# A change to a kernel

A Trainium2 kernel in raw Bass. Each change is traced through the code before it is run; then its result is given, and at the end why.

## The inputs

From the reference program:

~~~python
D_MODEL = 1024
BATCH = 1
SEQ = 128
DEPTH = 2
DEC_BATCH = 1
DEC_SEQ = 512
PAST_LEN = 128
GRID_W = 64
NA_HEADS = 8
NA_HEAD_DIM = 64
NA_WIN_H = 8
NA_WIN_W = 16
ML_HEADS = 4
ML_HEAD_DIM = 128
ML_CHUNK = 128
CONV_WIDTH = 3
D_FF = 2816
N_MOD = 9
EPS = 1e-6
ATTN_QBLOCK = 128
N_AB = (DEPTH + 1) // 2
N_C = DEPTH // 2
NA_WIDTH = NA_HEADS * NA_HEAD_DIM
ML_WIDTH = ML_HEADS * ML_HEAD_DIM
AB_IN = 3 * NA_WIDTH + 4 * ML_WIDTH + 4 * ML_HEADS
AB_OUT = NA_WIDTH + ML_WIDTH
AB_SPLITS = (NA_WIDTH, 2 * NA_WIDTH, 3 * NA_WIDTH, 3 * NA_WIDTH + ML_WIDTH, 3 * NA_WIDTH + 2 * ML_WIDTH, 3 * NA_WIDTH + 3 * ML_WIDTH, 3 * NA_WIDTH + 4 * ML_WIDTH)
SC_WIDTH = D_MODEL
kernel_name = 'hybrid_dit_natten_mlstm_shortconv_step'
_drawn_inputs = setup_inputs
def setup_inputs(seed: int = 0) -> dict:
    key = jax.random.key(seed)
    ks = jax.random.split(key, 24)
    f32 = jnp.float32
    D = D_MODEL
    nrm = lambda k, shape, s: jax.random.normal(k, shape, f32) * s
    ig_b = nrm(ks[17], (N_AB, 2, 1, ML_HEADS), 0.1)
    fg_b = 3.0 + 3.0 * jax.random.uniform(ks[18], (N_AB, 2, 1, ML_HEADS), f32)
    return {
        'x_prompt': nrm(ks[0], (BATCH, SEQ, D), 1.0),
        'x_sample': nrm(ks[1], (DEC_BATCH, DEC_SEQ, D), 1.0),
        'cache_k': nrm(ks[2], (DEC_BATCH, N_AB, NA_HEADS, PAST_LEN, NA_HEAD_DIM), 1.0),
        'cache_v': nrm(ks[3], (DEC_BATCH, N_AB, NA_HEADS, PAST_LEN, NA_HEAD_DIM), 1.0),
        'state_C': nrm(ks[4], (DEC_BATCH, N_AB, 2, ML_HEADS, ML_HEAD_DIM, ML_HEAD_DIM), 0.3),
        'state_n': nrm(ks[5], (DEC_BATCH, N_AB, 2, ML_HEADS, ML_HEAD_DIM), 0.3),
        'state_m': nrm(ks[6], (DEC_BATCH, N_AB, 2, ML_HEADS), 1.0),
        'c': nrm(ks[7], (DEC_BATCH, D), 1.0),
        'c_ctx': nrm(ks[8], (D,), 1.0),
        'ada_w': nrm(ks[9], (DEPTH, D, N_MOD * D), 0.5 * D ** -0.5),
        'ada_b': nrm(ks[10], (DEPTH, N_MOD * D), 0.1),
        'norm_g': 1.0 + nrm(ks[11], (DEPTH, 3, 2, D), 0.05),
        'ffn_w13': nrm(ks[12], (DEPTH, 2, D, 2 * D_FF), D ** -0.5),
        'ffn_w2': nrm(ks[13], (DEPTH, 2, D_FF, D), D_FF ** -0.5),
        'ab_w_in': nrm(ks[14], (N_AB, D, AB_IN), D ** -0.5),
        'ab_w_out': nrm(ks[15], (N_AB, AB_OUT, D), AB_OUT ** -0.5),
        'na_rpb': nrm(ks[16], (N_AB, NA_HEADS, 2 * NA_WIN_H - 1, 2 * NA_WIN_W - 1), 0.1),
        'ml_gate_b': jnp.concatenate([ig_b, fg_b], axis=2).reshape(N_AB, 4, ML_HEADS),
        'ml_hnorm': 1.0 + nrm(ks[19], (N_AB, ML_WIDTH), 0.05),
        'sc_w_in': nrm(ks[20], (N_C, D, 3 * SC_WIDTH), D ** -0.5),
        'sc_conv_w': nrm(ks[21], (N_C, CONV_WIDTH, SC_WIDTH), CONV_WIDTH ** -0.5),
        'sc_conv_b': nrm(ks[22], (N_C, SC_WIDTH), 0.02),
        'sc_w_out': nrm(ks[23], (N_C, SC_WIDTH, D), SC_WIDTH ** -0.5),
    }
def setup_inputs(seed=0):
    import zlib
    import numpy as np
    out = dict(_drawn_inputs(seed))
    spreads = {}
    factors = {'na_rpb': 37.588, 'ml_hnorm': 15.331, 'sc_conv_b': 8.0, 'cache_k': 6.852, 'cache_v': 5.73}
    for name, (base, spread) in spreads.items():
        noise = np.random.default_rng([zlib.crc32(name.encode()), seed]).standard_normal(out[name].shape)
        drawn = base * np.exp(spread * noise) if base else spread * noise
        out[name] = jnp.asarray(drawn.astype(out[name].dtype))
    for name, factor in factors.items():
        out[name] = (out[name] * factor).astype(out[name].dtype)
    return out
~~~

## The kernel

This version passes the check below. Parts that the changes do not touch are left out, as marked.

~~~python
from contextlib import ExitStack, contextmanager
import concourse.bass as bass
from concourse import mybir
F32 = mybir.dt.float32
F32R = mybir.dt.float32r
ALU = mybir.AluOpType
ACT = mybir.ActivationFunctionType
AX = mybir.AxisListType
P = 128
D = 1024
LAT, CTX = 512, 128
TOK = LAT + CTX
NT = TOK // P
CT = LAT // P
KD = D // P
HT = TOK // 2
FF = 2816
HF = FF // P // 2
# ... lines 19 to 27 left out
MLH, MLD = 4, 128
# ... lines 29 to 50 left out
HELD = {HF: HF - 4, KD: KD - 4}
FFN_IN, FFN_OUT = 2 * HF, 2 * HF
AB_UNITS = (AB_IN - NG) // P
# ... lines 54 to 63 left out
    def link(self, ins):
        self.n += 1
        ins.then_inc(self.sem, 1)
        self.eng.wait_ge(self.sem, self.n + self.off)
# ... lines 68 to 82 left out
def need(eng, sem, n):
    if not isinstance(n, int) or n > 0:
        eng.wait_ge(sem, n)
# ... lines 86 to 93 left out
def build(nc, x_prompt, x_sample, cache_k, cache_v, state_C, state_n, state_m, c, c_ctx, ada_w,
# ... lines 95 to 98 left out
    with ctx:
        sb = lambda name, shape, dt=F32: ctx.enter_context(nc.sbuf_tensor(name, shape, dt))
        sem = lambda name: ctx.enter_context(nc.semaphore(name))
        at = lambda name, shape, off, dt=F32: nc.alloc_sbuf_tensor_at(name, shape, dt, offset=off)
# ... lines 103 to 106 left out
        def take(name, shape, dt=F32):
# ... lines 108 to 116 left out
        X = take("x", [P, NT, D])
# ... lines 118 to 126 left out
        ut = take("u_tmp", [P, TOK])
        ident = take("ident", [P, P])
        sel = take("sel", [SQ + MLH, MLH, P])
        mlmask = take("mlmask", [P, 2, P])
# ... lines 131 to 141 left out
        hnorm = take("hnorm", [P, MLH])
# ... lines 143 to 148 left out
        ecol = take("e_cols", [P, 2, 2, NT, MLH])
        mpb = take("m_prev_b", [P, MLH, 2, NT])
        arena = o
# ... lines 152 to 170 left out
        held_hi, held_lo, held_raw = [], [], []
        for i in range(3):
# ... lines 173 to 175 left out
            held_raw.append(at(f"held_raw{i}", [P, 4, P], z + 2048)[:])
        assert held_at + 3 * 4096 <= end
        for i, (name, t) in enumerate([(name, t) for name in ("hT_hi", "hT_lo") for t in (NT - 2, NT - 1)]):
            tok = slice(t * P, (t + 1) * P)
# ... lines 180 to 185 stand in the diff
        a1 = arena + 20 * TOK * 4
        va = at("va_tok", [P, 9, NAH * NAD], a1)
        a2 = a1 + 9 * NAH * NAD * 4
        kmt = at("km_tok", [P, NT, MLH, MLD], a2)
# ... lines 190 to 200 left out
        hsum = at("h_sum", [P, NT, MLH, MLD], pt0)
# ... lines 202 to 216 left out
        half = KD // 2 * TOK * 4
        Wx = at("decay", [P, 2, MLH, P], hh + half)
        wi = at("w_inter", [P, 2, MLH, P], hh + half + 4096)
        htmp = at("h_tmp", [P, MLH, MLD], hh + half + 8192)
# ... lines 221 to 223 left out
        hssq = at("h_ssq", [P, NT * MLH], hl + half + 8192 + 480)
        hms = at("h_ms", [P, NT * MLH], hl + half + 8192 + 576)
        hr = at("h_r", [P, NT * MLH], hl + half + 8192 + 672)
        den = at("den", [P, 2, MLH], hl + half + 8192 + 768)
        vw = at("v_weighted", [P, 2, MLH, MLD + 1], p1)
        Cs = at("C_state", [P, 2, MLH, MLD + 1], p1 + 2 * 2080)
        PS = ctx.enter_context(nc.psum_tensor("psum", [P, 8, 512], F32))
        pair = lambda b: PS[:, b:b + 2, :]
        IN = [pair(0), pair(2)]
# ... lines 233 to 239 left out
        modd = nc.dram_tensor("modulation", (2, 2, NMOD), F32, kind="Internal").ap()
        biasd = nc.dram_tensor("bias_rep", (NAH * DR, QW, PADW), F32, kind="Internal").ap()
# ... lines 242 to 244 left out
        act_ready, out_ready, out_evac = sem("act_ready"), sem("out_ready"), sem("out_evac")
        out_last = sem("out_last")
# ... lines 247 to 249 left out
        held_loaded = [sem(f"held_loaded{i}") for i in range(HELD[HF])]
        held_hi_ok, held_lo_ok = sem("held_hi_ok"), sem("held_lo_ok")
# ... lines 252 to 258 left out
        ada_loaded = [sem("ada_loaded0"), sem("ada_loaded1")]
        ada_used = [sem("ada_used0"), sem("ada_used1")]
# ... lines 261 to 274 left out
        aT_done, aT_evac = sem("aT_done"), sem("aT_evac")
# ... lines 276 to 280 left out
        ml_rm, ml_x, ml_w, ml_wi, ml_qk, ml_st, ml_qs, ml_vw, ml_num, ml_c, ml_h, ml_cs = (sem(n) for n in (
            "ml_rm", "ml_x", "ml_w", "ml_wi", "ml_qk", "ml_st", "ml_qs", "ml_vw", "ml_num", "ml_c", "ml_h", "ml_cs"))
        ones_ok, st_out = sem("ones_ok"), sem("st_out")
        h_ssq_ok, h_r_ok, h_n_ok, hT2_done, hT2_evac = (sem(n) for n in (
# ... lines 285 to 287 left out
        ev, oe, ar, jb, bt, hb = Evacs(), 0, 0, 0, 0, 0
        for s, kind in enumerate(SUBS):
            b = UB[s]
            if kind == "ffn":
# ... lines 292 to 298 stand in the diff
                    jb += ph[-1]["jobs"] + ph[-1]["late"]
                    bt += 1 if ph[-1]["jobs"] else 0
                    jcol = ph[-1]["col"] + (ph[-1]["jobs"] + ph[-1]["late"]) * JW
                    b += FFN_IN + FFN_OUT - HELD[HF] * h
                    oe += 2 * NT
# ... lines 304 to 310 stand in the diff
                iv = ev.phase(b, SC_IN)
                ph = [dict(nin=b, iv=iv, iv_end=list(ev.n), nout=b + SC_IN, oe=oe, ar=ar, k=KD, held=HELD[KD])]
                oe += 2 * NT
                ar += KD
# ... lines 315 to 318 left out
        def inv(ph, n):
            first = ph["nin"] + ((n - ph["nin"]) % 2)
            return ph["iv"][n % 2] + (n - first) // 2 + 1
        def out_units(ph):
# ... lines 323 to 328 stand in the diff
        early = lambda s: plan[s - 1][-1]["k"] == HF
        half_of = lambda u: slice(4 * (u // 2 % 2), 4 * (u // 2 % 2) + 4)
        OR = lambda ph, d, t: (ph["oe"] // NT + d) * (NT - 1) + t + 1
        CB = 8
# ... lines 333 to 344 left out
        ML_STEPS = [(0, 0), (1, 3), (0, 1), (1, 2), (0, 2), (1, 1), (0, 3), (1, 0), (0, CT), (1, CT)]
# ... lines 346 to 352 left out
        def _(sp):
# ... lines 354 to 390 left out
            def load_bias(ph):
                J = ph["jobs"] + ph["late"]
# ... lines 393 to 395 left out
            def store_rows(ph):
                J = ph["jobs"] + ph["late"]
# ... lines 398 to 400 left out
            def load_cols(s):
                l, j = s // 3, s % 3
                for kind in range(2):
                    src = bass.AP(modd.tensor, modd[l, 0, (3 * j + kind) * D:].offset, [[KD, P], [NMOD, 2], [1, KD]])
                    dma(mcol[:, s % 2, kind], src).then_inc(cols_loaded, 16)
                dma(gpre[:, s % 2, :], norm_g[l, j, 0].rearrange("(p k) -> p k", k=KD)).then_inc(cols_loaded, 16)
            def load_gate(s):
# ... lines 408 to 410 left out
                src = bass.AP(modd.tensor, modd[l, 0, (3 * j + 2) * D:].offset, [[0, P], [NMOD, 2], [1, D]])
                dma(G[:], src).then_inc(gate_loaded, 16)
                dma(gpost[:], bass.AP(norm_g.tensor, norm_g[l, j, 1].offset, [[0, P], [1, D]])).then_inc(gate_loaded, 16)
            def load_in(w, nb, off, count, colof, stride, ph=None, done=None):
# ... lines 415 to 420 left out
                jobs = ph is not None and ph["jobs"]
                if nb:
                    body(1)
                if done is not None:
# ... lines 425 to 430 stand in the diff
                with sp.Fori(3 if jobs else 2, count + 1) as i:
# ... lines 432 to 440 stand in the diff
                    sp.wait_ge(w_lo_ok, n - 1)
                    dma(raw[:, n % 2, 0:4, :].rearrange("p a b -> p (a b)"),
                        w[row0 + k * P:row0 + (k + 1) * P, d * 512:(d + 1) * 512]).then_inc(w_loaded[n % 2], 16)
                    z, r = divmod(u, 3)
# ... lines 445 to 454 stand in the diff
                for ph in plan[s]:
                    nb = ph["nin"]
                    if kind == "ffn":
                        c0 = ph["half"] * HF * P
                        load_in(ffn_w13[l, f], nb, 0, HF, [FF + c0, c0], P, ph, done)
                        done = ph if ph["jobs"] else None
                        if ph["half"] == 1:
                            sp.wait_ge(mod_stored, 16 * ph["bt"])
# ... lines 463 to 474 left out
                    else:
                        def bias_head(h):
                            if h:
                                sp.wait_ge(bias_ok, h)
                            for b in range(2):
                                for r in range(ROWS):
                                    at0 = (h * DR + ROWS - 1 - r) * QW * PADW + b * CB * (PADW - 1) + QW - 1
                                    src = bass.AP(biasd.tensor, at0, [[PADW - 1, CB], [QW * PADW, ROWS], [1, XW]])
# ... lines 483 to 526 left out
                        sp.wait_ge(w_lo_ok, n - 1)
                        dma(raw[:, n % 2, 0:4, :].rearrange("p a b -> p (a b)"), ab_w_out[0][0:P, 0:512]).then_inc(w_loaded[n % 2], 16)
                        sp.wait_ge(kv_done, 32)
                        sp.wait_ge(na_ok, len(NA_ITEMS))
                        sp.wait_ge(aT_done, 4)
# ... lines 532 to 537 stand in the diff
                            dma(new_n[0, 0, dr].rearrange("h (p a) -> p h a", a=1), Cs[:, dr, :, MLD:MLD + 1], **slow).then_inc(st_out, 16)
                        sp.wait_ge(st_out, 16 * 6)
                        sp.wait_ge(ml_h, len(ML_STEPS))
# ... lines 541 to 547 stand in the diff
                dma(dst, X[:, t, :]).then_inc(y_stored, 16)
            sp.wait_ge(y_stored, 16 * NT)
        @block.tensor
        def _(pe):
# ... lines 552 to 566 left out
            def sum_jobs(ph):
                J = ph["jobs"] + ph["late"]
# ... lines 569 to 620 left out
            def in_unit(ph, r, i, per, width=P):
# ... lines 622 to 625 left out
                for k in range(KD):
                    hi, lo = w_hi[:, p, k, 0:width], w_lo[:, p, k, 0:width]
                    for a, b in ((hi, hT_hi), (hi, hT_lo), (lo, hT_hi)):
                        for h in range(2):
# ... lines 630 to 636 stand in the diff
                def weights(d, k, bank, t, begin, end):
                    tok = slice(t * P, (t + 1) * P)
                    if (d, k) in of:
                        u = of[d, k]
# ... lines 641 to 647 stand in the diff
                    if d == 0:
                        if t == 0:
                            pe.wait_ge(out_evac, ph["oe"])
# ... lines 651 to 656 stand in the diff
                            pe.wait_ge(in_evac[1], ph["iv_end"][1])
                        if t >= 3:
                            pe.wait_ge(out_evac, ph["oe"] + t - 2)
                for u, (d, k) in enumerate(units):
                    if held and d == 1:
                        continue
                    pe.wait_ge(w_lo_ok, ph["nout"] + u + 1)
                    if d == 0:
                        pe.wait_ge(act_ready, ph["ar"] + k + 1)
# ... lines 666 to 672 stand in the diff
                        if k == K - 1 and t < NT - 1:
                            last.then_inc(out_ready, 1)
                    last.then_inc(pe_unit, 1)
                if not held:
# ... lines 677 to 698 left out
            def mixing(ph):
# ... lines 700 to 830 left out
                def front(q):
                    dr, cc = ML_STEPS[q]
                    if q < 2:
                        pe.wait_ge(aT_evac, 4)
                        pe.wait_ge(M_moved, 32)
                    else:
                        pe.wait_ge(ml_x, q - 1)
                        pe.wait_ge(ml_wi, q - 1)
                    for h in range(MLH):
                        last = mm(PS[:, q % 2, h * P:(h + 1) * P], sel[dr * SQ:dr * SQ + MLH, h, :], Mdir[dr * SQ:dr * SQ + MLH, cc * P:(cc + 1) * P], start=True, stop=True)
                    last.then_inc(ml_rm, 1)
                    if q >= 2:
                        pe.wait_ge(ml_st, q - 1)
                    for h in range(MLH):
                        last = mm(PS[:, 2 + q % 2, h * P:(h + 1) * P], FT[:, 12 + h, cc * P:(cc + 1) * P], FT[:, 8 + h, cc * P:(cc + 1) * P], start=True, stop=True)
                    last.then_inc(ml_qk, 1)
                def back(q):
                    dr, cc = ML_STEPS[q]
                    inter = cc < CT
                    pe.wait_ge(ml_st, q + 1)
                    pe.wait_ge(ml_qs, min(q + 1, 8))
                    if q:
                        pe.wait_ge(ml_h, q)
                    else:
                        pe.wait_ge(col_ok, 2)
                        pe.wait_ge(st_loaded, 64)
                        pe.wait_ge(ones_ok, 2)
                    if q >= 2 and inter:
                        pe.wait_ge(ml_cs, q - 1)
                    for h in range(MLH):
                        o_ = PS[:, 4 + h // 2, (h % 2) * 256:(h % 2) * 256 + MLD + 1]
                        last = mm(o_, STs[:, q % 2, h, :], vmt[:, cc, h, :], start=True, stop=not inter)
                        if inter:
                            last = mm(o_, qs[:, q % 2, h, :], Cs[:, dr, h, :], start=False, stop=True)
                    last.then_inc(ml_num, 1)
                    if q in NEEDS_STATE:
                        j = NEEDS_STATE.index(q)
                        pe.wait_ge(ml_vw, j + 1)
                        if j:
                            pe.wait_ge(ml_cs, j)
# ... lines 871 to 887 stand in the diff
                turn_x(0, t)
            for s, kind in enumerate(SUBS):
# ... lines 890 to 892 left out
                for z, ph in enumerate(plan[s]):
# ... lines 894 to 902 left out
                    elif kind == "sc":
# ... lines 904 to 906 left out
                            for r in range(6):
                                in_unit(ph, r, i, 6)
# ... lines 909 to 915 stand in the diff
            act.wait_ge(s_c, 32)
            A(csil[:], ccol[:], ACT.Silu).then_inc(csil_ok, 1)
            def split(n, i=0, per=0, shape=None, u=0):
                act.wait_ge(w_loaded[n % 2], (n // 2 + 1 + i * (per // 2)) * 16)
                need(act, pe_unit, (n - 3 if u >= 2 else n - 1) + i * per if shape != "first" else n - 2)
                src, dst = raw[:, n % 2], w_hi[:, n % 2]
                if shape == "out":
                    src, dst = src[:, 0:4, :], dst[:, half_of(u), :]
# ... lines 924 to 932 stand in the diff
                done = (ssq_half, ssq_post)[d]
                if d:
                    act.wait_ge(*((ssq_post, NT * s + t) if t else (ssq_half, NT * (s + 1))))
                elif t:
                    act.wait_ge(ssq_half, NT * s + t)
                src = ub[:] if d else part[:, t, 0:512]
                A(junk[:, 0:512], src, ACT.Square, scale=D ** -0.5, accum_out=ssq[:, d, t:t + 1]).then_inc(done, 1)
# ... lines 940 to 947 left out
            def modulate(s, t, ks=range(KD)):
# ... lines 949 to 952 left out
                for k in ks:
                    last = A(h_mod[:, k, tok], TR(s, t)[:, k, :], ACT.Identity,
                             scale=mcol[:, s % 2, 1, cond(t), k:k + 1], bias=mcol[:, s % 2, 0, cond(t), k:k + 1])
# ... lines 956 to 968 left out
            def boundary(s):
# ... lines 970 to 993 left out
                        if q == NT - 1:
                            modulate(s, 3, range(6, KD))
# ... lines 996 to 1005 stand in the diff
                if not final:
                    split(ph["nout"] + len(units))
            def ffn_in(ph):
                nb = ph["nin"]
# ... lines 1010 to 1038 left out
            def mixing(ph):
# ... lines 1040 to 1101 left out
                for u in range(NU):
# ... lines 1103 to 1119 left out
                    if u == 9:
                        act.wait_ge(r_m, 1)
                        A(emrow[:], mrw[:], ACT.Exp, scale=-1.0).then_inc(r_em, 1)
                    if u == 10:
                        act.wait_ge(kc_done, 1)
                        A(kcT[:].rearrange("p a b -> p (a b)"), PS[:, 6, :], ACT.Copy).then_inc(kc_evac, 1)
                attention_hi(3, NU - 2)
# ... lines 1127 to 1145 stand in the diff
                for ph in plan[s]:
                    if kind == "ffn":
                        ffn_in(ph)
                    elif kind == "sc":
# ... lines 1150 to 1155 left out
        def _(pool):
            own = Steps(pool, s_pool)
# ... lines 1158 to 1179 left out
            for s, kind in enumerate(SUBS):
# ... lines 1181 to 1187 left out
                if kind == "ab":
# ... lines 1189 to 1194 left out
                    for h in range(NAH):
# ... lines 1196 to 1199 left out
                        for kind in range(3):
                            mask = namask[:, kind, None, :].to_broadcast([P, ROWS // 2, KW])
                            for a in range(2):
# ... lines 1203 to 1209 stand in the diff
                        c4 = slice(whole[n] * MLH, (whole[n] + 1) * MLH)
                        rsqrt(hr[:, c4], hms[:, c4], hssq[:, c4], MLH, 1.0 / MLD).then_inc(h_r_ok, 1)
                    for q, (dr, cc) in enumerate(ML_STEPS):
                        edge = P - 1 if dr == 0 else 0
                        if cc < CT:
                            pool.wait_ge(ml_wi, q + 1)
                            if q >= 2:
                                pool.wait_ge(ml_num, q - 1)
                            pool.tensor_tensor(qs[:, q % 2], FT[:, 8:12, cc * P:(cc + 1) * P], wi[:, q % 2], ALU.mult).then_inc(ml_qs, 1)
                        if q in NEEDS_STATE:
                            pool.wait_ge(ml_w, q + 1)
                            if nv >= 2:
                                pool.wait_ge(ml_c, nv - 1)
# ... lines 1223 to 1232 stand in the diff
            for t in range(NT):
                post_r(len(SUBS) - 1, t)
        @block.vector
        def _(dve):
            own = Steps(dve, s_dve)
# ... lines 1238 to 1242 left out
            def job_half(ph, q, h, i=0):
# ... lines 1244 to 1247 left out
                for k in range(KD // 2):
                    for cd in range(2):
# ... lines 1250 to 1255 left out
                        else:
                            ins = V.scalar_tensor_tensor(acc[:, cd, :], w, col, acc[:, cd, :], ALU.mult, ALU.add)
# ... lines 1258 to 1265 left out
            def job_rows(ph):
# ... lines 1267 to 1270 left out
                V.tensor_tensor(mrow[0:n], PS[0:n, MODSUM, 0:2 * SQ].rearrange("p (a b) -> p a b", a=2),
                                adab[0:n, None, :].to_broadcast([n, 2, SQ]), ALU.add).then_inc(mrow_ok, 1)
            def split(n, i=0, per=0, shape=None, u=0):
                dve.wait_ge(w_hi_ok, n + 1 + i * per)
                a, b, d_ = raw[:, n % 2], w_hi[:, n % 2], w_lo[:, n % 2]
                if shape == "out":
                    a, b, d_ = a[:, 0:4, :], b[:, half_of(u), :], d_[:, half_of(u), :]
# ... lines 1278 to 1286 stand in the diff
                    own.link(V.tensor_copy(mcol[:, 0].rearrange("p a c k -> p a k c"), PS[:, 0, 0:4 * KD].rearrange("p (a k c) -> p a k c", a=2, c=2)))
                dve.wait_ge(cols_loaded, 16 + 48 * s)
                m = mcol[:, s % 2, 1]
                g = gpre[:, s % 2, None, :].to_broadcast([P, 2, KD])
                V.scalar_tensor_tensor(m, m, 1.0, g, ALU.add, ALU.mult).then_inc(cols_ready, 1)
            def gate_tile(s):
                dve.wait_ge(gate_loaded, 32 * (s + 1))
                w = 1.0 if s % 3 == 1 else 0.5
                V.scalar_tensor_tensor(G[:], G[:], w, gpost[:, None, :].to_broadcast([P, 2, D]), ALU.mult, ALU.mult).then_inc(gate_ready, 1)
# ... lines 1296 to 1378 left out
            def out_phase(s, ph):
                K, jobs, late = ph["k"], ph.get("jobs", 0), ph.get("late", 0)
# ... lines 1381 to 1396 stand in the diff
                        job_rows(ph)
                if final and s + 1 < len(SUBS):
                    scale_cols(s + 1)
                if not final:
                    split(ph["nout"] + 2 * K)
                    for t in range(NT):
                        evac(ph, 1, t)
# ... lines 1404 to 1406 left out
            def ffn_pair(ph, i, last):
# ... lines 1408 to 1421 left out
                if isinstance(i, int):
                    hi, lo = act_hi[:, i, :], act_lo[:, i, :]
# ... lines 1424 to 1468 left out
            def mixing(ph):
# ... lines 1470 to 1553 left out
                for u in range(NU):
# ... lines 1555 to 1585 left out
                    if u in AT_UNIT:
                        attention_lo(AT_UNIT[u], u - 1)
                    if u == 14:
# ... lines 1589 to 1594 stand in the diff
                    dve.wait_ge(ml_rm, q + 1)
# ... lines 1596 to 1625 stand in the diff
                        dve.wait_ge(ml_c, j + 1)
                        dve.wait_ge(ml_wi, q + 1)
                        cu = pair(6).rearrange("p a (b c) -> p (a b) c", b=2)[:, :, 0:MLD + 1]
                        if cc < CT:
                            for h in range(MLH):
                                last = V.scalar_tensor_tensor(Cs[:, dr, h, :], Cs[:, dr, h, :], wi[:, q % 2, h, edge:edge + 1], cu[:, h, :], ALU.mult, ALU.add)
                        else:
# ... lines 1633 to 1668 stand in the diff
            for s, kind in enumerate(SUBS):
                boundary(s) if s else opening()
# ... lines 1671 to 1679 left out
NEEDS_STATE = [0, 1, 2, 3, 4, 5, 8, 9]
# ... lines 1681 to 1685 left out
def constants():
    import numpy as np
    ident = np.eye(P, dtype=np.float32)
# ... lines 1689 to 1692 left out
    mlmask = np.stack([np.where(s <= t, 0.0, BIG), np.where(s >= t, 0.0, BIG)], axis=1).astype(np.float32)
# ... lines 1694 to 1697 left out
def kernel(**inputs):
# ... lines 1699 to 1706 left out
    for name, a in data.items():
        arrays[f"in_{name}_dram"] = a
        args.append(nc.dram_tensor(f"in_{name}_dram", a.shape, _mybir.dt.from_np(a.dtype), kind="ExternalInput").ap())
    for i, shape in enumerate(_OUTS):
        args.append(nc.dram_tensor(f"out_{i}_dram", shape, _mybir.dt.float32, kind="ExternalOutput").ap())
# ... lines 1712 to 1714 left out
~~~

## The check

Each version is built for the chip and then run in the instruction-level simulator with its race detector on. The run must end, and the outputs must be finite and agree with the reference within bounds. A version can fail by a data race, a semaphore race, a deadlock, NaN or inf, wrong values, a read of memory that it has not written, or a refusal by the build. The simulator fills memory that was never written with NaN and refuses most reads of bytes that still belong to an earlier tile.

## Change 1, to the kernel above

~~~diff
--- before.py
+++ after.py
@@ -180,6 +180,12 @@
             held_hi.append(at(f"held_hi{3 + i}", [P, KD, TOK], where[name], F32R)[:, 0:4, tok])
             held_lo.append(at(f"held_lo{3 + i}", [P, KD, TOK], where[name], F32R)[:, 4:8, tok])
             held_raw.append(at(f"held_raw{3 + i}", [P, KD, TOK], where[name])[:, 4:8, tok])
+        held_ab = []
+        for i in range(HELD[KD]):
+            z = arena + 20 * TOK * 4 + i * 4096
+            held_ab.append((at(f"held_ab_hi{i}", [P, 4, P], z, F32R)[:], at(f"held_ab_lo{i}", [P, 4, P], z + 2048, F32R)[:],
+                            at(f"held_ab_raw{i}", [P, 4, P], z + 2048)[:]))
+        held_of = lambda ph, i: held_ab[i] if ph.get("ab") else (held_hi[i], held_lo[i], held_raw[i])
         FT = at("featT", [P, 20, TOK], arena)
         mix = at("mix_act", [P, 2, 2, 4, TOK], arena, F32R)
         slot_at = lambda i: arena + i * TOK * 4
@@ -292,7 +298,7 @@
                 ph = []
                 for h in range(2):
                     iv = ev.phase(b, FFN_IN)
-                    ph.append(dict(nin=b, iv=iv, iv_end=list(ev.n), nout=b + FFN_IN, oe=oe, ar=ar, k=HF, half=h, held=HELD[HF] * h,
+                    ph.append(dict(sub=s, nin=b, iv=iv, iv_end=list(ev.n), nout=b + FFN_IN, oe=oe, ar=ar, k=HF, half=h, held=HELD[HF] * h,
                                    jobs=JOBS[s][2][h] if s in JOBS else 0, late=JOBS[s][3][h] if s in JOBS else 0, jb=jb,
                                    layer=JOBS[s][0] if s in JOBS else 0, col=jcol if h else (JOBS[s][1] if s in JOBS else 0)))
                     ph[-1]["bt"] = bt
@@ -304,7 +310,7 @@
                     ar += HF
             elif kind == "ab":
                 iv = ev.phase(b, AB_UNITS + 1)
-                ph = [dict(nin=b, iv=iv, iv_end=list(ev.n), nout=b + AB_UNITS + 1, oe=oe, ar=ar, k=KD, held=HELD[KD])]
+                ph = [dict(nin=b, iv=iv, iv_end=list(ev.n), nout=b + AB_UNITS + 1, oe=oe, ar=ar, k=KD, held=HELD[KD], ab=True)]
                 oe += 2 * NT
                 ar += KD
             else:
@@ -323,6 +329,8 @@
             K, H = ph["k"], ph["held"]
             return [(d, k) for d in range(2) for k in range(K) if not (d == 1 and k < H)]
         LOAD_HELD = {HF: (3, 6, 9, 9, 10, 10, 11), KD: (3, 4, 5, 6)}
+        SPLIT_HELD = {HF: (5, 8, 11, 11, 12, 12, 13), KD: (6, 7, 8, 9)}
+        AB_SPLIT = 6
         def held_at(ph, u):
             return [i for i in range(ph["held"]) if LOAD_HELD[ph["k"]][i] == u]
         HM = lambda s, t: (NT + 1) * s + t + 1
@@ -425,6 +433,7 @@
                     store_rows(done)
                 if jobs:
                     load_bias(ph)
+                    need(sp, out_last, 0 if ph["half"] else ph["sub"])
                     load_job(ph, 0)
                     body(2)
                     load_job(ph, 1)
@@ -432,9 +441,9 @@
                     body(i)
                     if jobs:
                         load_job(ph, -1, i)
-            def load_out(s, w, row0, ph, u0=0):
+            def load_out(s, w, row0, ph, u0=0, u1=99):
                 for u, (d, k) in enumerate(out_units(ph)):
-                    if u < u0:
+                    if not u0 <= u < u1:
                         continue
                     n = ph["nout"] + u
                     jobs, late = ph.get("jobs", 0), ph.get("late", 0)
@@ -445,10 +454,10 @@
                     if r < 2 and z < late:
                         load_job(ph, jobs + z, parts=(r,))
                     for i in held_at(ph, u):
-                        if i == 0:
+                        if i == 0 and not ph.get("ab"):
                             sp.wait_ge(act_ready, ph["ar"] + ph["k"])
                             sp.wait_ge(pe_unit, ph["nout"])
-                        dma(held_raw[i], w[row0 + i * P:row0 + (i + 1) * P, 512:D].rearrange("p (a b) -> p a b", b=P)).then_inc(held_loaded[i], 16)
+                        dma(held_of(ph, i)[2], w[row0 + i * P:row0 + (i + 1) * P, 512:D].rearrange("p (a b) -> p a b", b=P)).then_inc(held_loaded[i], 16)
             done = None
             for s, kind in enumerate(SUBS):
                 l, f = s // 3, s % 3 // 2
@@ -532,6 +541,7 @@
                         for dr in range(2):
                             dma(Cs[:, dr, :, 0:MLD], state_C[0, 0, dr].rearrange("h p e -> p h e")).then_inc(st_loaded, 16)
                             dma(Cs[:, dr, :, MLD:MLD + 1], state_n[0, 0, dr].rearrange("h (p a) -> p h a", a=1), **slow).then_inc(st_loaded, 16)
+                        load_out(s, ab_w_out[0], 0, ph, 1, AB_SPLIT)
                         for dr in range(2):
                             sp.wait_ge(ml_cs, 7 + dr)
                             dma(new_C[0, 0, dr].rearrange("h p e -> p h e"), Cs[:, dr, :, 0:MLD]).then_inc(st_out, 16)
@@ -541,7 +551,7 @@
                         sp.wait_ge(mod_stored, 32)
                         load_gate(s)
                         load_cols(s + 1)
-                        load_out(s, ab_w_out[0], 0, ph, 1)
+                        load_out(s, ab_w_out[0], 0, ph, AB_SPLIT)
             for t in range(NT):
                 sp.wait_ge(x_new, NT * len(SUBS) - NT + t + 1)
                 dst = ys[:, t, :] if t < CT else yp[:, 0, :]
@@ -630,7 +640,7 @@
                             last = mm(IN[p][0:width, h, 0:HT], a, b[:, k, h * HT:(h + 1) * HT],
                                       start=(k == 0 and a is hi and b is hT_hi), stop=(k == KD - 1 and a is lo))
                 last.then_inc(pe_unit, 1)
-            def out_phase(s, ph, a_hi, a_lo):
+            def out_phase(s, ph, a_hi, a_lo, turns=None):
                 K, units = ph["k"], out_units(ph)
                 held = ph["held"]
                 of = {dk: u for u, dk in enumerate(units)}
@@ -641,7 +651,7 @@
                         p = (ph["nout"] + u) % 2
                         b_hi, b_lo = (z[:, p, half_of(u), :] for z in (w_hi, w_lo))
                     else:
-                        b_hi, b_lo = held_hi[k], held_lo[k]
+                        b_hi, b_lo = held_of(ph, k)[0:2]
                     out = PS[:, bank, :].rearrange("p (a b) -> p a b", b=P)
                     return three(out, a_hi(k)[:, tok], a_lo(k)[:, tok], b_hi, b_lo, begin, end)
                 def bank_free(d, t):
@@ -651,6 +661,14 @@
                             need(pe, mrow_ok, ph.get("bt", 0))
                         if t == NT - 1:
                             pe.wait_ge(in_evac[0], ph["iv_end"][0])
+                        if ph.get("ab"):
+                            if t == NT - 1:
+                                pe.wait_ge(ml_x, len(ML_STEPS) - 1)
+                                pe.wait_ge(ml_wi, len(ML_STEPS) - 1)
+                            elif t < 2:
+                                pe.wait_ge(ml_h, len(ML_STEPS))
+                            else:
+                                pe.wait_ge(ml_cs, len(NEEDS_STATE))
                     else:
                         if t == 0:
                             pe.wait_ge(in_evac[0], ph["iv_end"][0])
@@ -666,7 +684,9 @@
                     elif k == 2 and ph.get("jobs"):
                         pe.wait_ge(out_evac, ph["oe"] + NT)
                         sum_jobs(ph)
-                    for t in range(NT):
+                    if turns is not None and d == 0 and k == 3:
+                        turns()
+                    for t in ((NT - 1, 0, 1, 2, 3) if ph.get("ab") and k == 0 else range(NT)):
                         if k == 0:
                             bank_free(d, t)
                         last = weights(d, k, OUT[d][t], t, k == 0, k == K - 1)
@@ -871,17 +891,24 @@
                         for h in range(MLH):
                             last = mm(PS[:, 6 + h // 2, (h % 2) * 256:(h % 2) * 256 + MLD + 1], kmt[:, cc, h, :], vw[:, j % 2, h, :], start=True, stop=True)
                         last.then_inc(ml_c, 1)
-                for q in range(len(ML_STEPS) + 1):
-                    if q < len(ML_STEPS):
-                        front(q)
-                    if q:
-                        back(q - 1)
+                front(0)
+                front(1)
+                for q in range(len(ML_STEPS)):
+                    if q + 2 < len(ML_STEPS):
+                        front(q + 2)
+                    back(q)
+            def turn_heads():
                 pe.wait_ge(h_n_ok, NT)
+                pe.wait_ge(ml_x, len(ML_STEPS))
+                pe.wait_ge(ml_wi, len(ML_STEPS))
+                pe.wait_ge(ml_st, len(ML_STEPS))
+                for h in range(MLH):
+                    nc.tensor.transpose(PS[:, 3, h * P:(h + 1) * P], hsum[:, CT, h, :], ident[:])
                 for h in range(MLH):
                     if h >= 2:
                         pe.wait_ge(hT2_evac, h - 1)
-                    for t in range(NT):
-                        last = nc.tensor.transpose(PS[:, 2 * (h % 2) + t // 4, (t % 4) * P:(t % 4 + 1) * P], hsum[:, t, h, :], ident[:])
+                    for t in range(CT):
+                        last = nc.tensor.transpose(PS[:, 1 + h % 2, t * P:(t + 1) * P], hsum[:, t, h, :], ident[:])
                     last.then_inc(hT2_done, 1)
             ACT_HI, ACT_LO = lambda k: act_hi[:, k, :], lambda k: act_lo[:, k, :]
             for t in range(NT):
@@ -909,7 +936,7 @@
                         out_phase(s, ph, ACT_HI, ACT_LO)
                     else:
                         mixing(ph)
-                        out_phase(s, ph, lambda k: mix[:, k // 4, 0, k % 4, :], lambda k: mix[:, k // 4, 1, k % 4, :])
+                        out_phase(s, ph, lambda k: mix[:, k // 4, 0, k % 4, :], lambda k: mix[:, k // 4, 1, k % 4, :], turn_heads)
         @block.scalar
         def _(act):
             A = nc.scalar.activation
@@ -924,9 +951,9 @@
                 elif shape == "gates":
                     src, dst = src[:, :, 0:NG], dst[:, :, 0:NG]
                 A(dst, src, ACT.Copy).then_inc(w_hi_ok, 1)
-            def split_held(s, i):
+            def split_held(s, ph, i):
                 act.wait_ge(held_loaded[i], 16 * held_use(s, i))
-                A(held_hi[i], held_raw[i], ACT.Copy).then_inc(held_hi_ok, 1)
+                A(held_of(ph, i)[0], held_of(ph, i)[2], ACT.Copy).then_inc(held_hi_ok, 1)
             def square_out(s, d, t):
                 ph = plan[s][-1]
                 act.wait_ge(out_evac, ph["oe"] + d * NT + t + 1)
@@ -996,10 +1023,11 @@
                 modulate(s, NT - 1)
             def out_splits(s, ph, final):
                 K, units = ph["k"], out_units(ph)
-                for u in range(1, len(units)):
+                for u in range(AB_SPLIT if ph.get("ab") else 1, len(units)):
                     split(ph["nout"] + u, shape="out", u=u)
-                    for i in (i for i in range(ph["held"]) if min(LOAD_HELD[K][i] + 2, len(units) - 1) == u):
-                        split_held(s, i)
+                    for i in range(ph["held"]):
+                        if SPLIT_HELD[K][i] == u:
+                            split_held(s, ph, i)
                 if final:
                     for t in range(NT):
                         square_out(s, 0, t)
@@ -1127,19 +1155,34 @@
                 act.wait_ge(in_evac[0], ph["iv_end"][0])
                 act.wait_ge(in_evac[1], ph["iv_end"][1])
                 A(FT[:, 16:20, :], FT[:, 16:20, :], ACT.Sigmoid).then_inc(om_ok, 1)
+                whole = [z[1] for q, z in enumerate(ML_STEPS) if z[1] in [y[1] for y in ML_STEPS[:q]]]
+                whole_at = [q for q, z in enumerate(ML_STEPS) if z[1] in [y[1] for y in ML_STEPS[:q]]]
+                def head_squares(n):
+                    act.wait_ge(ml_h, whole_at[n] + 1)
+                    if n:
+                        act.wait_ge(h_ssq_ok, n)
+                    c4 = whole[n] * MLH
+                    for h in range(MLH):
+                        last = A(htmp[:, h, :], hsum[:, whole[n], h, :], ACT.Square, accum_out=hssq[:, c4 + h:c4 + h + 1])
+                    last.then_inc(h_ssq_ok, 1)
                 for q, (dr, cc) in enumerate(ML_STEPS):
                     act.wait_ge(ml_x, q + 1)
+                    A(Wx[:, q % 2], Wx[:, q % 2], ACT.Exp, scale=-1.0).then_inc(ml_w, 1)
                     if q == 0:
                         act.wait_ge(col_ok, 2)
                     if q >= 2:
-                        act.wait_ge(ml_h, q - 1)
                         act.wait_ge(ml_qs, min(q - 1, 8))
-                        act.wait_ge(ml_vw, sum(1 for z in NEEDS_STATE if z < q - 1))
                         act.wait_ge(ml_cs, sum(1 for z in NEEDS_STATE if z < q - 1))
                     for h in range(MLH):
                         last = A(wi[:, q % 2, h, :], PS[:, q % 2, h * P:(h + 1) * P], ACT.Exp, scale=-1.0, bias=mpb[:, h, dr, cc:cc + 1])
                     last.then_inc(ml_wi, 1)
-                    A(Wx[:, q % 2], Wx[:, q % 2], ACT.Exp, scale=-1.0).then_inc(ml_w, 1)
+                    if q - 2 in whole_at:
+                        head_squares(whole_at.index(q - 2))
+                    if q in (1, 3, 5):
+                        split(ph["nout"] + (q + 1) // 2, shape="out", u=(q + 1) // 2)
+                head_squares(NT - 1)
+                for u in range(4, AB_SPLIT):
+                    split(ph["nout"] + u, shape="out", u=u)
             split(0)
             for s, kind in enumerate(SUBS):
                 boundary(s) if s else opening()
@@ -1203,7 +1246,8 @@
                                 last = pool.tensor_tensor(T2[:, h % 2, kind, a * P:(a + 1) * P].rearrange("p (b r c) -> p b r c", r=ROWS // 2, c=CB),
                                                           blocks(rawb[:, 4 * a:4 * a + 4, XS[kind]:XS[kind] + KW]), blocks(mask), ALU.add)
                         last.then_inc(bias_ok, 1)
-                    nv, nd = 0, 0
+                    nv = 0
+                    whole_at = [q for q, z in enumerate(ML_STEPS) if z[1] in [y[1] for y in ML_STEPS[:q]]]
                     whole = [z[1] for q, z in enumerate(ML_STEPS) if z[1] in [y[1] for y in ML_STEPS[:q]]]
                     def head_r(n):
                         pool.wait_ge(h_ssq_ok, n + 1)
@@ -1223,10 +1267,8 @@
                             wl = Wx[:, q % 2, :, edge:edge + 1].to_broadcast([P, MLH, MLD + 1])
                             pool.tensor_tensor(vw[:, nv % 2], vmt[:, cc], wl, ALU.mult).then_inc(ml_vw, 1)
                             nv += 1
-                        if cc in [z[1] for z in ML_STEPS[:q]]:
-                            nd += 1
-                            if nd >= 2:
-                                head_r(nd - 2)
+                        if q - 2 in whole_at:
+                            head_r(whole_at.index(q - 2))
                     head_r(NT - 1)
                 for t in range(NT):
                     gate_first_half(s, t)
@@ -1278,9 +1320,10 @@
                 elif shape == "gates":
                     a, b, d_ = (z[:, :, 0:NG] for z in (a, b, d_))
                 V.tensor_tensor(d_, a, b.bitcast(F32), ALU.subtract).then_inc(w_lo_ok, 1)
-            def split_held(s, i):
+            def split_held(s, ph, i):
                 dve.wait_ge(held_hi_ok, plan[s][-1]["hb"] + i + 1)
-                V.tensor_tensor(held_lo[i], held_raw[i], held_hi[i].bitcast(F32), ALU.subtract).then_inc(held_lo_ok, 1)
+                hi, lo, src = held_of(ph, i)
+                V.tensor_tensor(lo, src, hi.bitcast(F32), ALU.subtract).then_inc(held_lo_ok, 1)
             def scale_cols(s):
                 if s == 0:
                     dve.wait_ge(first_mm, PRO + 1)
@@ -1381,16 +1424,19 @@
                 units = out_units(ph)
                 assert 1 + 3 * late < K + 2
                 final = ph is plan[s][-1]
-                for u in range(1, len(units)):
+                for u in range(AB_SPLIT if ph.get("ab") else 1, len(units)):
                     split(ph["nout"] + u, shape="out", u=u)
-                    if final and u == 4:
+                    if final and u == (4 if K == HF else AB_SPLIT):
                         gate_tile(s)
-                    for i in (i for i in range(ph["held"]) if min(LOAD_HELD[K][i] + 2, len(units) - 1) == u):
-                        split_held(s, i)
+                    for i in range(ph["held"]):
+                        if SPLIT_HELD[K][i] == u:
+                            split_held(s, ph, i)
                     z, r = divmod(u - 1, 3)
                     if r < 2 and 0 <= z < late:
                         job_half(ph, jobs + z, r)
                     if u == K + (3 if final else 2):
+                        if ph.get("ab"):
+                            dve.wait_ge(st_out, 16 * 6)
                         for t in range(NT):
                             evac(ph, 0, t)
                     if u == K + 3 and jobs:
@@ -1589,6 +1635,8 @@
                         values(8)
                     tick(ticks(u)[2])
                 attention_lo(3, NU - 2)
+                dve.wait_ge(aT_evac, 4)
+                dve.sem_inc(act_ready, KD // 2)
                 seen = set()
                 def decay(q):
                     dr, cc = ML_STEPS[q]
@@ -1596,30 +1644,32 @@
                     if q >= 2:
                         dve.wait_ge(ml_st, q - 1)
                         dve.wait_ge(ml_vw, sum(1 for z in NEEDS_STATE if z < q - 1))
-                    e = ecol[:, 0, dr, cc, :, None].to_broadcast([P, MLH, P])
                     rm = PS[:, q % 2, :].rearrange("p (h t) -> p h t", h=MLH)
-                    own.link(V.tensor_tensor(Wx[:, q % 2], rm, e, ALU.subtract))
-                    V.tensor_tensor(Wx[:, q % 2], Wx[:, q % 2], mlmask[:, dr, None, :].to_broadcast([P, MLH, P]), ALU.add).then_inc(ml_x, 1)
-                def finish(q):
-                    dr, cc = ML_STEPS[q]
-                    edge = P - 1 if dr == 0 else 0
+                    for h in range(MLH):
+                        last = V.scalar_tensor_tensor(Wx[:, q % 2, h, :], rm[:, h, :], ecol[:, 0, dr, cc, h:h + 1], mlmask[:, dr, :], ALU.subtract, ALU.add)
+                    last.then_inc(ml_x, 1)
+                def score(q):
                     dve.wait_ge(ml_w, q + 1)
                     dve.wait_ge(ml_qk, q + 1)
                     if q >= 2:
                         dve.wait_ge(ml_num, q - 1)
                     V.tensor_tensor(STs[:, q % 2], PS[:, 2 + q % 2, :].rearrange("p (h t) -> p h t", h=MLH), Wx[:, q % 2], ALU.mult).then_inc(ml_st, 1)
+                def finish(q):
+                    dr, cc = ML_STEPS[q]
+                    edge = P - 1 if dr == 0 else 0
                     dve.wait_ge(ml_num, q + 1)
                     num = pair(4).rearrange("p a (b c) -> p (a b) c", b=2)
                     dn = den[:, q % 2, :]
                     own.link(V.tensor_tensor(dn, num[:, :, MLD], ecol[:, 1, dr, cc, :], ALU.max))
                     own.link(V.scalar_tensor_tensor(dn, num[:, :, MLD], -1.0, dn, ALU.mult, ALU.max))
                     own.link(V.reciprocal(dn, dn))
-                    r_ = den[:, q % 2, :, None].to_broadcast([P, MLH, MLD])
                     if cc in seen:
-                        own.link(V.tensor_tensor(htmp[:], num[:, :, 0:MLD], r_, ALU.mult))
-                        V.tensor_tensor(hsum[:, cc], hsum[:, cc], htmp[:], ALU.add).then_inc(ml_h, 1)
+                        for h in range(MLH):
+                            last = V.scalar_tensor_tensor(hsum[:, cc, h, :], num[:, h, 0:MLD], dn[:, h:h + 1], hsum[:, cc, h, :], ALU.mult, ALU.add)
+                        last.then_inc(ml_h, 1)
                     else:
                         seen.add(cc)
+                        r_ = den[:, q % 2, :, None].to_broadcast([P, MLH, MLD])
                         V.tensor_tensor(hsum[:, cc], num[:, :, 0:MLD], r_, ALU.mult).then_inc(ml_h, 1)
                     if q in NEEDS_STATE:
                         j = NEEDS_STATE.index(q)
@@ -1633,36 +1683,38 @@
                             last = V.tensor_copy(Cs[:, dr], cu)
                         last.then_inc(ml_cs, 1)
                 whole = [cc for q, (dr, cc) in enumerate(ML_STEPS) if cc in [z[1] for z in ML_STEPS[:q]]]
-                def head_square(n):
-                    cc = whole[n]
-                    own.link(V.tensor_tensor(htmp[:], hsum[:, cc], hsum[:, cc], ALU.mult))
-                    V.tensor_reduce(hssq[:, cc * MLH:(cc + 1) * MLH], htmp[:], AX.X, ALU.add).then_inc(h_ssq_ok, 1)
                 def head_scale(n):
                     cc = whole[n]
                     dve.wait_ge(h_r_ok, n + 1)
                     r_ = hr[:, cc * MLH:(cc + 1) * MLH, None].to_broadcast([P, MLH, MLD])
                     V.tensor_tensor(hsum[:, cc], hsum[:, cc], r_, ALU.mult).then_inc(h_n_ok, 1)
+                whole_at = [q for q, z in enumerate(ML_STEPS) if z[1] in [y[1] for y in ML_STEPS[:q]]]
                 decay(0)
-                done = 0
+                decay(1)
+                score(0)
                 for q in range(len(ML_STEPS)):
+                    if q + 2 < len(ML_STEPS):
+                        decay(q + 2)
                     if q + 1 < len(ML_STEPS):
-                        decay(q + 1)
+                        score(q + 1)
                     finish(q)
-                    if ML_STEPS[q][1] in [z[1] for z in ML_STEPS[:q]]:
-                        dve.wait_ge(ml_h, q + 1)
-                        head_square(done)
-                        if done:
-                            head_scale(done - 1)
-                        done += 1
-                head_scale(4)
+                    if q - 2 in whole_at:
+                        head_scale(whole_at.index(q - 2))
+                    if q in (1, 3, 5):
+                        split(ph["nout"] + (q + 1) // 2, shape="out", u=(q + 1) // 2)
+                head_scale(NT - 1)
+                for u in range(4, AB_SPLIT):
+                    split(ph["nout"] + u, shape="out", u=u)
                 dve.wait_ge(om_ok, 1)
                 for h in range(MLH):
                     dve.wait_ge(hT2_done, h + 1)
-                    V.scalar_tensor_tensor(ut[:], aT(h), hnorm[:, h:h + 1], FT[:, 16 + h, :], ALU.mult, ALU.mult).then_inc(hT2_evac, 1)
+                    for src, c in ((PS[:, 1 + h % 2, :], slice(0, LAT)), (PS[:, 3, h * P:(h + 1) * P], slice(LAT, TOK))):
+                        last = V.scalar_tensor_tensor(ut[:, c], src, hnorm[:, h:h + 1], FT[:, 16 + h, c], ALU.mult, ALU.mult)
+                    last.then_inc(hT2_evac, 1)
                     dve.wait_ge(hT2_evac, h + 1)
                     own.link(V.tensor_copy(mix[:, 1, 0, h, :], ut[:]))
                     own.link(V.tensor_tensor(mix[:, 1, 1, h, :], ut[:], mix[:, 1, 0, h, :].bitcast(F32), ALU.subtract))
-                dve.sem_inc(act_ready, KD)
+                    dve.sem_inc(act_ready, 1)
             split(0)
             scale_cols(0)
             V.tensor_reduce(quad[:], ident[:].rearrange("p (q c) -> p c q", c=SQ), AX.X, ALU.add).then_inc(quad_ok, 1)
~~~

### Trace

1. Hunks in order.
   - `held_ab`: four 4096-byte sets at `arena + 20*TOK*4`, selected by `held_of`.
   - Plan dicts gain `sub` and `ab`. `SPLIT_HELD` and `AB_SPLIT = 6` are new.
   - SP: wait on `out_last` before job 0; `load_out` cut into 1..5 and 6..11; the i == 0 held waits are skipped for ab.
   - PE: new `bank_free` waits, turns before k = 3, tile 4 first at k = 0, `front` two steps ahead, `turn_heads` on banks 1, 2, 3.
   - ACT: `head_squares`, exp before `wi`, two waits dropped, splits 1..5 inside mixing.
   - Pool: `head_r` at q-2.
   - DVE: `st_out` wait, `act_ready` as 4 + 1×4, fused decay and `hsum`, `score` separated from `finish`, head turn from banks 1/2 and 3.

2. Bytes of `held_ab`. The base is `a1`. Four sets take 16384 bytes. `va_tok` takes 9*512*4 = 18432, and `kmt` starts at `a2` after it, so K for the mLSTM is untouched. Does attention still read `va` when the DMA lands? SP passes `kv_done` 32, `na_ok` at all items and `aT_done` 4 before `load_out(s, ab_w_out[0], 0, ph, 1, AB_SPLIT)`; the first held load is at u = 3. The skipped `act_ready` and `pe_unit` waits protected the old places, the hT one among them. Other names placed at `a1` would be in lines left out.

3. Who reuses that region next? Jobs of the following FFN may load there, and the new `need(sp, out_last, ...)` holds job 0 until earlier out phases end. Could that wait hang? Everything PE needs for the earlier out phase has been issued by SP before this line, so PE advances. The increment of `out_last` is left out; one per held phase would give s for sub s.

4. `SPLIT_HELD`. The old rule for HF, with 22-7 = 15 units, gives min(L+2, 14) = 5,8,11,11,12,12,13, identical to the new tuple. For KD the values move from 5..8 to 6..9 on both ACT and DVE; loads stay at 3..6. With `range(AB_SPLIT, 12)` all four are reached, and `K + 3 = 11` is reached too.

5. Weight slots. Unit u uses `n % 2` and `half_of(u)`, so u and u+4 share one. u=1 waits `pe_unit` nout, u=2 nout-1, u=3 nout; each covers the in unit last using the slot. u=4 and u=5 wait nout+1 and nout+2, meaning out units 0 and 1. Raw has two slots: load u=5 waits `w_lo_ok` nout+4, which is split 3, issued by DVE at q = 5. ACT splits 1, 2, 3 at q = 1, 3, 5, in the same order as DVE.

6. Does step 5 make a circle with PE? PE unit 0 needs `act_ready` ar+1, given by `sem_inc(act_ready, 4)` before the mLSTM; it also needs `ml_h` 10, `ml_cs` 8, `ml_x` and `ml_wi` 9. None waits on splits 4 or 5. Units 0..2 precede `turns()` at k = 3, whose `h_n_ok` 5 is issued by DVE before it waits for splits 4 and 5. SP's u = 6 load waits `w_lo_ok` nout+5, split 4, and `st_out`. The chain moves.

7. The mLSTM pipeline, first trips. DVE runs decay 0, decay 1, score 0, then decay 2, score 1, finish 0. decay 2 wants `ml_rm` 3, from `front(2)`, which wants `ml_x` 1, `ml_wi` 1 and `ml_st` 1: all come from decay 0 and score 0. Then `back(0)` wants `ml_st` 1 and `ml_qs` 1. Finish 0 gets `ml_num` 1.

8. Middle trip q = 6. DVE decay 8 wants `ml_rm` 9, `ml_st` 7 and `ml_vw` 6. `front(8)` wants `ml_x` 7, `ml_wi` 7, `ml_st` 7. ACT's wi 6 wants `ml_qs` 5 and `ml_cs` 5, from finish 4; `head_squares(0)` wants `ml_h` 5, also finish 4. Pool runs qs 6 on `ml_num` 5, then `head_r(0)`. DVE `head_scale(0)` comes after finish 6. Last trip q = 9: no more fronts, score 9 was issued at trip 8, finish 9 gives `ml_h` 10 and `ml_cs` 8.

9. Dropped waits on ACT. `wi[q%2]` was last read at q-2 by Pool (`ml_qs` q-1) and by DVE's state update (`ml_cs` count z < q-1). At q = 9 the thresholds are 8 and 6; step 7 needs no state. `Wx` is rewritten only after decay, which itself waits `ml_st` q-1 and `ml_vw`. The removed `ml_h` and `ml_vw` protected nothing else visible for `wi`.

10. PSUM banks. DVE reads rm of bank q%2 and ACT waits `ml_x` q+1 before reading that bank, so those two readers stay apart, as the Trainium skill on PSUM demands per bank and quadrant. Bank 0 at k = 0 waits for step 8's readers. Banks 4, 5 wait `ml_h` 10, banks 6, 7 `ml_cs` 8, provided `OUT[0]` is 4, 5, 6, 7, 0 (left out; the existing in_evac waits agree).

11. `turn_heads`. Bank 3 takes four 128-column CT transposes, 512 columns; banks 1 and 2 alternate. `ml_x`, `ml_wi` and `ml_st` at 10 free them. Does DVE read a bank being written? Head 2 waits `hT2_evac` 1, head 3 waits 2, and bank 3 is finished before the first `hT2_done`. The d = 1 outputs follow the k = 7 unit, whose `act_ready` ar+8 comes after every evacuation.

12. `act_ready`: 4 + 4 = 8 = KD. Is mix half 0 complete at the first increment? A sequencer increment does not wait for engine work, yet DVE first waits `aT_evac` 4. Whether that counts the lo subtraction is in left-out lines; PE uses the same count to reuse the banks. In the head loop both mix writes are `own.link`ed before the increment.

13. Fused operands. `(rm - e) + mask` and `num * dn + hsum` each have one PSUM input and a `[P,1]` SBUF scalar; the PSUM page permits one PSUM tensor input. `dn` is linked after the reciprocal, avoiding the stale scalar that the Vector page warns of. The two-part `ut` write is waited by `hT2_evac` before its copy.

14. `head_squares`: repeats sit at q = 4, 5, 6, 7, 9; n = 0..3 run at 6..9 and n = 4 after the loop. `htmp` has ACT as sole user, ordered by `h_ssq_ok` n. Pool reads `hssq` at n+1, DVE scales on `h_r_ok`. `Cs` stores are held against evac by `st_out` 96.

15. Forecast. The riskiest accesses are the first `act_ready` increment, closed by `dve.wait_ge(aT_evac, 4)` as far as printed, and the held loads over `va`, closed by `sp.wait_ge(aT_done, 4)` and `na_ok`. No fault follows from the printed lines; the residue is in hidden aliases. A pass is expected.

Verdict before the run: it passes the check (chance of passing: 77 in 100).

### Result

The version passed the check.

## Why change 1 passed

A near version failed with a data race:

~~~text
RaceCondition: Single-core race (core 0)
WRITE(ada_raw_93) without proper synchronization with prior op READ(held_ab_hi1_121) which is PE instruction #5104, but this WRITE is only synchronized with PE instructions through #5076. The current op is SDMA packets on HWDGE queue of SP (qSPDynamicHW) engines 0,1,2,3,4,5,6,7,8,9,10,11,12,13,14,15 (#386 on engine 0).
Prior Instruction I-5367 :  PE Matmult out=[dt.float32@psum_set+1024:[[4096, 128], [1, 512]]] in=[dt.float32r@held_ab_hi1_121_set:[[512, 128], [1, 512]], dt.float32r@mix_act_131_set+768:[[10240, 128], [1, 128]]] start_tensor_calc=False stop_tensor_calc=False tile_size=(128, 128) tile_position=(0, 0) 
[cut]
~~~

From that version to this one:

~~~diff
--- before.py
+++ after.py
@@ -299,5 +299,5 @@
                 for h in range(2):
                     iv = ev.phase(b, FFN_IN)
-                    ph.append(dict(nin=b, iv=iv, iv_end=list(ev.n), nout=b + FFN_IN, oe=oe, ar=ar, k=HF, half=h, held=HELD[HF] * h,
+                    ph.append(dict(sub=s, nin=b, iv=iv, iv_end=list(ev.n), nout=b + FFN_IN, oe=oe, ar=ar, k=HF, half=h, held=HELD[HF] * h,
                                    jobs=JOBS[s][2][h] if s in JOBS else 0, late=JOBS[s][3][h] if s in JOBS else 0, jb=jb,
                                    layer=JOBS[s][0] if s in JOBS else 0, col=jcol if h else (JOBS[s][1] if s in JOBS else 0)))
@@ -434,4 +434,5 @@
                 if jobs:
                     load_bias(ph)
+                    need(sp, out_last, 0 if ph["half"] else ph["sub"])
                     load_job(ph, 0)
                     body(2)
~~~

The place most likely to break is the new home of the held weights. `z = arena + 20 * TOK * 4 + i * 4096` puts part of the ab phase's `held_ab` sets in bytes that the adaptation-weight buffer `ada_raw` also covers. PE reads the held sets in the second output half (d = 1, k < 4), and those reads come at the end of the ab out phase. SP meanwhile has only DMAs to issue and runs ahead into the next FFN, where `load_job(ph, 0)` fills `ada_raw`.

The line that holds it is `need(sp, out_last, 0 if ph["half"] else ph["sub"])`, which stands before `load_job(ph, 0)`. For the FFN that follows ab, likely sub 2, SP waits for `out_last` 2. The increment of `out_last` is left out; the clean run agrees with one increment per sub, after its last held matmul.

The near version differs only in that line and in the `sub=s` that feeds it. Its message names the pair: the SP-queue WRITE of `ada_raw_93` against the PE READ of `held_ab_hi1_121`, instruction #5104, with the write ordered only behind PE through #5076. The rule is that a DMA write must be ordered after the last read of the same bytes, here by a semaphore. It comes from the message; the Trainium skill adds that engines synchronize only through semaphores.

On a chip. No chip run of this version is shown, and a pass in the simulator leaves that open.

The trace in hindsight. Step 3 decided it: it saw that jobs of the following FFN may load over the held sets and that the new wait holds job 0. It did not name PE's held reads as the other side, and it took the count of `out_last` as a guess from left-out lines; step 15 then ranked two other accesses as riskiest.

Step 7 is false in "all come from decay 0 and score 0": `ml_wi` 1 comes from ACT's exponential into `wi`, which at q = 0 follows `ml_x` 1 and `col_ok` 2.

Steps 10 (the banks in `OUT[0]`) and 12 (what `aT_evac` counts) rested on left-out lines. The clean run shows no conflict there in the simulator.

To carry over. When a change moves weights that an engine reads late in a phase into reused bytes, find the next writer of those bytes, here a DMA queue that runs ahead into the next phase, and check that a wait before its first write covers the last read.
